# A change to a kernel

A Trainium2 kernel in raw Bass. Each change is traced through the code before it is run; then its result is given, and at the end why.

## The inputs

From the reference program:

~~~python
D_MODEL = 1024
BATCH = 1
SEQ = 512
DEPTH = 4
N_MIXERS = 4
EPS = 1e-6
CONV_WIDTH = 1024
CONV_K = 3
FOX_HEADS = 8
FOX_HEAD_DIM = 128
FOX_WIDTH = FOX_HEADS * FOX_HEAD_DIM
Q_BLOCK = 128
GDN_HEADS = 8
GDN_HEAD_DIM = 128
GDN_WIDTH = GDN_HEADS * GDN_HEAD_DIM
GDN_CONV_K = 4
GDN_CHUNK = 64
SWA_HEADS = 16
SWA_KV_HEADS = 4
SWA_GROUP = SWA_HEADS // SWA_KV_HEADS
SWA_HEAD_DIM = 64
SWA_WIDTH = SWA_HEADS * SWA_HEAD_DIM
SWA_KV_WIDTH = SWA_KV_HEADS * SWA_HEAD_DIM
WINDOW = 128
ROPE_THETA = 10000.0
N_CONV_LAYERS = (DEPTH + 3) // 4
N_FOX_LAYERS = (DEPTH + 2) // 4
N_GDN_LAYERS = (DEPTH + 1) // 4
N_SWA_LAYERS = DEPTH // 4
DEPTH_2 = 1
N_MEM = 256
SB_HEADS = 8
SB_HEAD_DIM = 64
SB_WIDTH = SB_HEADS * SB_HEAD_DIM
ML_HEADS = 4
ML_HEAD_DIM = 128
ML_WIDTH = ML_HEADS * ML_HEAD_DIM
ML_CONV = 4
ML_CHUNK = 128
XA_HEADS = 4
XA_HEAD_DIM = 128
XA_WIDTH = XA_HEADS * XA_HEAD_DIM
N_BRANCH = 3
D_FF = 2816
FF_CONV = 3
IN_TOTAL = sum(IN_SIZES)
_drawn_inputs = setup_inputs
def setup_inputs(seed=0):
    out = dict(first_inputs(seed))
    for name, value in second_inputs(seed + 1).items():
        if name != "x":
            out[name + "_2"] = value
    return out
def setup_inputs(seed=0):
    import zlib
    import numpy as np
    out = dict(_drawn_inputs(seed))
    spreads = {}
    factors = {'swa_sinks': 8.0,
     'g_mix_2': 4.313,
     'ml_conv_b_2': 64.0,
     'ml_b_i_2': 200.0,
     'ml_g_out_2': 34.358,
     'g_mem_2': 8.0,
     'xa_g_q_2': 8.0,
     'xa_g_k_2': 8.0,
     'g_ffn_2': 13.55,
     'ff_conv_b_2': 27.482}
    for name, (base, spread) in spreads.items():
        noise = np.random.default_rng([zlib.crc32(name.encode()), seed]).standard_normal(out[name].shape)
        drawn = base * np.exp(spread * noise) if base else spread * noise
        out[name] = __import__('jax').numpy.asarray(drawn.astype(out[name].dtype))
    for name, factor in factors.items():
        out[name] = (out[name] * factor).astype(out[name].dtype)
    return out
~~~

## The kernel

This version passes the check below. Parts that the changes do not touch are left out, as marked.

~~~python
from contextlib import ExitStack
import numpy as np
import concourse.bass as bass
from concourse import mybir
P = 128
T = 512
D = 1024
NT = T // P
ND = D // P
MEM = 256
FOX_H = GDN_H = 8
ML_H = XA_H = 4
SWA_H, SWA_KV = 16, 4
SB_H = 8
HD = 64
# ... lines 16 to 19 left out
KU = 8
RAW, SPLIT, BANKS = 3, 3, 3
def stream():
    units, tiles = [], {}
    def tile(weight, i, kc, cols, operand, tokens=T, k0=0, tag=None):
        tiles[tag or (weight, i)] = len(tiles)
        for k in range(0, kc, KU):
            n = min(KU, kc - k)
            units.append((weight, i, k0 + k, n, cols, operand, tokens, k == 0, k + n == kc, len(tiles) - 1))
    def residual(weight):
        for i in range(ND):
            tile(weight, i, ND, P, "y")
    for j in range(ND):
        for part in (1, 2, 0, 3):
# ... lines 34 to 37 left out
        for part in range(4):
# ... lines 39 to 43 left out
        for part in range(4):
# ... lines 45 to 47 left out
        tile("swa_w_in", i, ND, P, "xw3")
    for j in range(ND):
        tile("swa_w_in", j, ND, P, "xw3")
        tile("swa_w_in", 12 + j, ND, P, "xw3")
# ... lines 52 to 57 left out
        for part in range(4):
            tile("w_ml", part * ML_H + h, ND, P, "xw4")
    for j in range(SB_H // 2):
        for part in range(3):
# ... lines 62 to 81 left out
UNITS, TILES = stream()
# ... lines 83 to 88 left out
COL = {}
for _n, _k in COL_NAMES:
    COL[_n] = sum(k for _, k in COL_NAMES[:len(COL)])
NCOL = sum(k for _, k in COL_NAMES)
# ... lines 93 to 101 stand in the diff
    p, f = np.arange(P)[:, None], np.arange(P)[None, :]
    m = {"ident": p == f, "ones": p >= 0 * f, "mean_d": (p >= 0 * f) / D, "mean_h": (p >= 0 * f) / P,
         "upper_incl": f >= p, "upper": f > p, "neg_lower_incl": -1.0 * (f <= p), "neg_ones": -1.0 * (p >= 0 * f),
         "causal_add": np.where(f <= p, 0, NEG), "window_add": np.where(f > p, 0, NEG)}
    half = HD // 2
    rot = np.zeros((P, P))
    for o in range(P):
        lo = o % HD < half
        rot[o + half if lo else o - half, o] = -1.0 if lo else 1.0
    m["rot"] = rot
    for g in range(2):
        dup = 1.0 * (p == g * HD + f % HD)
# ... lines 114 to 123 left out
def inv_freq():
    half = HD // 2
    freq = (np.float32(10000.0) ** (-np.arange(half, dtype=np.float32) / np.float32(half))).astype(np.float32)
    return np.ascontiguousarray(freq[np.arange(P) % half][:, None])
def block_program(nc, a, out):
    f32, f32r, i32 = mybir.dt.float32, mybir.dt.float32r, mybir.dt.int32
    ALU, ACT, AX = mybir.AluOpType, mybir.ActivationFunctionType, mybir.AxisListType
    mult, add, sub, mx, mn = ALU.mult, ALU.add, ALU.subtract, ALU.max, ALU.min
    with ExitStack() as ctx:
        def sb(name, shape, dt=f32):
            return ctx.enter_context(nc.sbuf_tensor(name, shape, dt))
        sems = {}
        def s(name):
            if name not in sems:
                sems[name] = ctx.enter_context(nc.semaphore(name))
            return sems[name]
        x = sb("x", [P, ND, T])
        xw_hi, xw_lo = sb("xw_hi", [P, ND, T], f32r), sb("xw_lo", [P, ND, T], f32r)
        y_hi, y_lo = sb("y_hi", [P, 8, T], f32r), sb("y_lo", [P, 8, T], f32r)
# ... lines 143 to 146 left out
        w_hi, w_lo = sb("w_hi", [P, SPLIT, KU * P], f32r), sb("w_lo", [P, SPLIT, KU * P], f32r)
        rstd = sb("rstd", [P, T])
        cols, mats = sb("cols", [P, NCOL]), sb("mats", [P, len(MATS), P])
        rows = sb("rows", [8, len(ROW_NAMES)])
        freq, sinks = sb("freq", [P, 1]), sb("sinks", [P, SWA_H])
        v_tmp, sq = sb("v_tmp", [P, T]), sb("sq", [P, 3, T])
        ARENA = 12560
        arena = sb("arena", [P, ARENA])
        ps_lin = ctx.enter_context(nc.psum_tensor("ps_lin", [P, BANKS, T], f32))
        ps_att = ctx.enter_context(nc.psum_tensor("ps_att", [P, 4, T], f32))
        ps_aux = ctx.enter_context(nc.psum_tensor("ps_aux", [P, T], f32))
        operands = {"y": (y_hi, y_lo), "merged": (xw_hi, xw_lo), "u": (y_hi, y_lo)}
        def carve():
            at = [0]
            def take(*shape):
                n = int(np.prod(shape))
                view = arena[:, at[0]:at[0] + n]
                at[0] += n
                assert at[0] <= ARENA, at[0]
                if len(shape) == 2:
                    view = view.rearrange("p (a b) -> p a b", a=shape[0])
                if len(shape) == 3:
                    view = view.rearrange("p (a b c) -> p a b c", a=shape[0], b=shape[1])
                return view
# ... lines 171 to 173 left out
        def mat(name):
            return mats[:, MAT[name], :]
# ... lines 176 to 180 left out
        def blk(ap, i, n=1):
            return ap[:, i * P:(i + n) * P]
        FOX_HD = ML_HD = XA_HD = P
        GDN_SCALE = P ** -0.5
        SWA_BASE = [0, P, 0, 2 * P]
        MAGIC = 1.5 * 2.0 ** 23
        TWO_PI = [2 * np.pi, 6.28125, float(np.float32(0.0019350051879882812)), 2 * np.pi - 6.28125 - 0.0019350051879882812]
        PI_F = float(np.nextafter(np.float32(np.pi), np.float32(0)))
# ... lines 189 to 191 left out
        A = carve()
        conv = dict(c=A(T), u=A(2 + T), t=A(T), b=A(T), z=A(T), s=A(T))
        A = carve()
        fox = dict(q=A(2, T), k=A(2, T), v=A(2, T), z=A(2, T), L=A(NT, T), PT=A(NT, T), cb=A(T), vt=A(NT, P),
                   c=A(T), ab=A(T), r1=A(T), ones=A(T), st=A(3, NT))
        A = carve()
        gdn = dict(q=A(2, T), k=A(2, T), v=A(2, T), z=A(2, T), kb=A(T), qd=A(2, T), DT=A(T), LT=A(T), Tm=A(T), U=A(T),
                   QK=A(T), eG=A(2, T), kd=A(T), beta=A(T), g=A(T), u=A(3 + T), t=A(T), n=A(T),
                   S=A(P), cols=A(4, NT, 8), ea=A(1))
        gdn.update(be=gdn["kb"], el=gdn["qd"][:, 0, :], r1=gdn["DT"], r2=gdn["LT"], r3=gdn["kd"], ones=gdn["QK"],
# ... lines 202 to 210 stand in the diff
        kv_end = 2 * ND * MEM
        mem_k, mem_v = mk[:, 0:XA_H, :], mk[:, XA_H:2 * XA_H, :]
        A = carve()
        A(2 * XA_H * MEM)
        ml = dict(q=A(2, T), k=A(2, T), v=A(T), o=A(2, T), u=A(3 + T), t=A(T), m=A(T), nm=A(T), M=A(T), em=A(T),
                  rn=A(T), den=A(T), t2=A(T), ST=A(W4), vt=A(NT, P), gc=A(NT, 4))
        ml.update(g=ml["t2"], ones=ml["rn"], r1=ml["den"])
        A = carve()
# ... lines 219 to 223 left out
        A = carve()
        A(2 * XA_H * MEM)
        xa = dict(q=A(4, T), L=A(NT, MEM), PT=A(2, T), n=A(T), st=A(3, NT))
        mg = dict(m=A(ND, T), sg=A(2, T), t=A(T))
        A = carve()
        ff = dict(v=A(2 + T), g=A(2 + T), tv=A(T), tg=A(2, T), s=A(2, T))
        A = carve()
        A(2 * XA_H * MEM)
        xf = A(ND, T)
        def tile_of(weight, i):
            return TILES[(weight, i)]
        def bank_read(t):
            return s(f"evacuated{t % BANKS}")
        def reads(t):
            return t // BANKS + 1
        GDN_FILL = {"tok": 4, "squares": 4, "A": 5, "U0": 3}
        BRANCHES = ("w_sb_out_2", "w_ml_out_2", "w_xa_out_2")
        NORM_COL = [("norm_w", 0), ("norm_w", ND), ("norm_w", 2 * ND), ("norm_w", 3 * ND), ("g_mix_2", 0), ("g_ffn_2", 0)]
# ... lines 242 to 244 left out
        def _(sp):
            def weights(n):
                w, i, k0, kc, c = UNITS[n][:5]
                sp.dma_start(raw[:, n % RAW, 0:kc * c], a[w][i][:, k0 * c:(k0 + kc) * c]).then_inc(s(f"w_raw{n % RAW}"), 16)
# ... lines 249 to 266 left out
        def _(pool):
# ... lines 268 to 274 left out
        def _(dve):
            count = {}
            def made(name):
                count[name] = count.get(name, 0) + 1
                return count[name]
            def step(ins):
                ins.then_inc(s("dve_step"), 1)
                dve.wait_ge(s("dve_step"), made("dve_step"))
            def tt(o, p, q, op):
                return dve.tensor_tensor(o, p, q, op)
            def ts(o, p, a1, op0, a2=None, op1=None):
                return dve.tensor_scalar(o, p, a1, a2, op0, op1) if op1 else dve.tensor_scalar(o, p, a1, None, op0)
            def stt(o, p, sc, q, op0, op1):
                return dve.scalar_tensor_tensor(o, p, sc, q, op0, op1)
            lo_done = [0]
            def subtract(n):
                kc, c = UNITS[n][3], UNITS[n][4]
                dve.wait_ge(s("w_rounded"), n + 1)
                tt(w_lo[:, n % SPLIT, 0:kc * c], raw[:, n % RAW, 0:kc * c], w_hi[:, n % SPLIT, 0:kc * c].bitcast(f32), sub).then_inc(s("w_split"), 1)
                lo_done[0] = n + 1
            def weights(t):
                while lo_done[0] < min(LAST_UNIT[t] + SPLIT, len(UNITS)):
                    subtract(lo_done[0])
            def take(t, ahead=True):
                if ahead:
                    weights(t)
                assert lo_done[0] > LAST_UNIT[t]
                dve.wait_ge(s("unit_done"), LAST_UNIT[t] + 1)
                return ps_lin[:, t % BANKS, :], f"evacuated{t % BANKS}"
# ... lines 304 to 310 stand in the diff
                dve.wait_ge(s(ready), made(ready))
            def normed(m, norm):
                name, base = NORM_COL[norm]
                ts(xw_hi[:, m, :], x[:, m, :], col(name, base + m), mult).then_inc(s("x_ready"), 1)
                dve.wait_ge(s("x_ready"), made("x_ready"))
                stt(xw_lo[:, m, :], x[:, m, :], col(name, base + m), xw_hi[:, m, :].bitcast(f32), mult, sub).then_inc(s("xw_ready"), 1)
                dve.wait_ge(s("xw_ready"), made("xw_ready"))
            def add_square(k, m):
                if k and m:
                    dve.wait_ge(s("sq_ready"), ND * k + m + 1)
                    tt(sq[:, 0, :], sq[:, 0, :], sq[:, 1 + m % 2, :], add).then_inc(s("sq_added"), 1)
                    dve.wait_ge(s("sq_added"), made("sq_added"))
            def residual(tiles, norm, beside=None):
# ... lines 324 to 330 stand in the diff
                        add_square(norm if norm < 4 else 6, m - 1)
                    if beside:
                        beside(m)
                add_square(norm if norm < 4 else 6, ND - 1)
            def conv_taps(t, u, taps, weight, stride, j, bias=None, signal=None):
# ... lines 336 to 392 left out
                        step(dve.tensor_reduce(st[:, 0, i:i + 1], F["L"][:, i, 0:n], AX.X, mx))
# ... lines 394 to 409 left out
                        dve.tensor_copy(F["PT"][:, j, j * P:], ps_att[:, j, j * P:]).then_inc(s("fox_pt_dve"), 1)
# ... lines 411 to 539 left out
                            dve.tensor_copy(F["S"], ps_aux[:, 0:P]).then_inc(s("gdn_state"), 1)
# ... lines 541 to 576 left out
            def mem_normed(m):
                if m == 0:
                    dve.wait_ge(s("mem_sq"), 4)
                    for n in (4, 2, 1):
                        tt(mem_sq[:, 0:n * MEM], mem_sq[:, 0:n * MEM], mem_sq[:, n * MEM:2 * n * MEM], add).then_inc(s("mem_added"), 1)
# ... lines 582 to 601 stand in the diff
                for g in range(2):
                    dve.wait_ge(s("swa_kdup"), 2 * kt + g + 1)
                    step(tt(F["k"][:, 2 * kt + g, :], ps_att[:, 2 * g, :], F["cos"], mult))
                    step(tt(F["qr"], ps_att[:, 2 * g + 1, :], F["sin"], mult))
# ... lines 606 to 673 stand in the diff
                    add_square(4, m - 1)
            add_square(4, ND - 1)
            dve.wait_ge(s("rstd_mem"), 1)
            def memory(i):
                evac(tile_of("w_mem_kv_2", i), (mem_k if i < XA_H else mem_v)[:, i % XA_H, :], tokens=MEM, scale=rstd_mem)
# ... lines 679 to 761 left out
            def sb_sums(n):
                W = F["W"][n % 4]
# ... lines 764 to 783 left out
                dve.tensor_copy(v_tmp[:], ps_aux[:]).then_inc(s("head_out"), 1)
# ... lines 785 to 791 left out
            for n in range(SB_H):
                j, even = n // 2, n % 2 == 0
                more = j < SB_H // 2 - 1
                if more:
                    sb_tile(0 if even else 2, j + 1)
                if even:
# ... lines 798 to 800 left out
                    src = ps_aux[:].rearrange("p (b c) -> p b c", b=NT)
                    for half in range(2):
                        d = slice(half * HD, (half + 1) * HD)
                        dve.tensor_copy(F["vp"][:, half, :, d], src[:, :, d]).then_inc(s("sb_v"), 1)
# ... lines 805 to 818 left out
            def gate_in(n):
                evac(tile_of("w_gate", n), mg["sg"][:, n % 2, :])
            def gate_out(n):
                b, m = n // ND, n % ND
                dve.wait_ge(s("gate_tanh"), n + 1)
# ... lines 824 to 830 stand in the diff
                dve.wait_ge(s("xa_qrn"), h + 1)
                stt(F["q"][:, h, :], F["q"][:, h, :], col("xa_g_q_2"), F["n"], mult, mult).then_inc(s("xa_q"), 1)
                dve.wait_ge(s("xa_q"), made("xa_q"))
            xa_norm_q(0)
            for h in range(XA_H):
                st = F["st"]
                for g in range(2):
                    dve.wait_ge(s("sm_scores"), SCORES["xa"] + 2 * h + g + 1)
                    last = dve.tensor_reduce(st[:, 0, 2 * g:2 * g + 2], ps_att[:, g, :].rearrange("p (a b) -> p a b", a=2), AX.X, mx)
                step(last)
                ts(st[:, 0, :], st[:, 0, :], -(XA_HD ** -0.5), mult).then_inc(s("sm_max"), 1)
                dve.wait_ge(s("sm_max"), made("sm_max"))
# ... lines 843 to 845 left out
                dve.wait_ge(s("sm_exp"), SM["xa"] + h + 1)
                step(dve.reciprocal(st[:, 2, :], st[:, 1, :]))
                tt(F["L"], F["L"], st[:, 2, :].unsqueeze(2).to_broadcast([P, NT, MEM]), mult).then_inc(s("sm_p"), 1)
                dve.wait_ge(s("sm_p"), made("sm_p"))
# ... lines 850 to 852 left out
                    dve.tensor_copy(F["PT"][:, b, :], ps_att[:, 2 + b, :]).then_inc(s("xa_pt"), 1)
# ... lines 854 to 856 left out
                dve.wait_ge(s("sm_out"), 16 + h + 1)
                dve.tensor_copy(v_tmp[:], ps_aux[:]).then_inc(s("head_out"), 1)
                dve.wait_ge(s("head_out"), made("head_out"))
# ... lines 860 to 870 left out
            step(dve.memset(F["g"][:, 0:2], 0.0))
            dve.wait_ge(s("rstd_ready"), 7)
            def down(g):
# ... lines 874 to 880 stand in the diff
                evac(tile_of("w_up_2", NF + c), F["g"][:, 2:2 + T])
                conv_taps(F["tg"][:, c % 2, :], F["g"], 3, "ff_conv_w_2", 2 * NF, NF + c, bias=col("ff_conv_b_2", NF + c), signal="ff_gate")
                dve.wait_ge(s("ff_silu"), c + 1)
                step(tt(v_tmp[:], F["tv"], F["s"][:, c % 2, :], mult))
# ... lines 885 to 889 left out
        def _(act):
            count = {}
            def made(name):
                count[name] = count.get(name, 0) + 1
                return count[name]
# ... lines 895 to 897 left out
            def activation(o, i, func, **k):
                if func in table and table[func] != loaded[0]:
                    loaded[0] = table[func]
                    act.preload_act_table_set(loaded[0])
                return act.activation(o, i, func, **k)
            def use(func):
                if table[func] != loaded[0]:
                    loaded[0] = table[func]
                    act.preload_act_table_set(loaded[0])
            def step(ins):
                ins.then_inc(s("act_step"), 1)
                act.wait_ge(s("act_step"), made("act_step"))
# ... lines 910 to 1065 left out
            for r in range(GDN_H + 1):
# ... lines 1067 to 1078 left out
                    gdn_head(r - 1, fill)
                while done < 4 * ND:
                    fill(1)
                for _ in pieces:
# ... lines 1083 to 1111 stand in the diff
                    for pairs in range(2):
# ... lines 1113 to 1118 stand in the diff
            F = ml
            R4 = slice(0, 4)
            act.wait_ge(s("softplus_in"), 3)
            step(activation(F["em"][R4, :], F["r1"][R4, :], ACT.Abs))
            step(activation(F["em"][R4, :], F["em"][R4, :], ACT.Exp, scale=-1.0))
            activation(F["em"][R4, :], F["em"][R4, :], ACT.Ln, bias=1.0).then_inc(s("softplus_out"), 1)
            act.wait_ge(s("softplus_out"), made("softplus_out"))
            act.wait_ge(bank_read(tile_of("w_mem_kv_2", XA_H - 1)), reads(tile_of("w_mem_kv_2", XA_H - 1)))
            activation(sq[:, 0:2, :].rearrange("p a b -> p (a b)"), mem_k.rearrange("p a b -> p (a b)"), ACT.Square).then_inc(s("xa_ksq"), 1)
# ... lines 1128 to 1130 left out
            for r in range(ML_H + 1):
                h = r - 1
                for part in range(4):
                    if h >= 0:
                        if part == 0:
                            act.wait_ge(s("ml_bc"), h + 1)
                            activation(F["M"], ps_aux[:], ACT.Copy).then_inc(s("ml_M"), 1)
# ... lines 1138 to 1225 left out
        def _(pe):
            waited = {}
            def need(name, n):
                if n > waited.get(name, 0):
                    pe.wait_ge(s(name), n)
                    waited[name] = n
            at = [0, 0]
            y_layer = {"conv_w_out": 0, "fox_w_out": 1, "gdn_w_out": 2, "swa_w_out": 3}
            def project(chunks):
                for _ in range(chunks):
                    n, k = at
                    weight, i, k0, kc, c, operand, tokens, first, last, t = UNITS[n]
                    slot, bank, kk = n % SPLIT, t % BANKS, k0 + k
                    if k == 0:
                        need("w_split", n + 1)
                        if first and t >= BANKS:
                            need(f"evacuated{bank}", reads(t - BANKS))
                    if operand.startswith("xw"):
                        need("xw_ready", ND * int(operand[2:]) + kk + 1)
                        hi, lo = xw_hi[:, kk, :], xw_lo[:, kk, :]
                    elif operand == "mem":
                        need("mem_ready", kk + 1)
                        hi, lo = (z[:, (kk % 2) * MEM:(kk % 2 + 1) * MEM] for z in y_at(8 + kk // 2))
                    else:
                        base = {"w_ml_out_2": 4, "w_xa_out_2": 8}.get(operand, 0)
                        ready = {"w_sb_out_2": ("sb_y", kk + 1), "w_ml_out_2": ("ml_y", kk + 1), "w_xa_out_2": ("xa_y", kk + 1),
                                 "merged": ("merged", kk + 1), "u": ("u_ready", kk + 1)}.get(operand)
                        need(*(ready or ("y_ready", ND * y_layer[weight] + kk + 1)))
                        hi, lo = y_at((base + kk) % 12)
                    wh, wl = w_hi[:, slot, k * c:(k + 1) * c], w_lo[:, slot, k * c:(k + 1) * c]
                    o = ps_lin[0:c, bank, 0:tokens]
                    pe.matmul(o, wh, hi, start=first and k == 0, stop=False)
                    pe.matmul(o, wh, lo, start=False, stop=False)
                    ins = pe.matmul(o, wl, hi, start=False, stop=last and k == kc - 1)
# ... lines 1260 to 1265 stand in the diff
                    while at[0] < len(UNITS) and UNITS[at[0]][9] == t:
                        project(1)
            aux_reader = [("rstd_ready", 1)]
            def aux(reader, n):
                last, aux_reader[0] = aux_reader[0], (reader, n)
                return s(last[0]), last[1]
            def mm(o, l, r, start=True, stop=True):
                return pe.matmul(o, l, r, start=start, stop=stop)
            def tr(o, i, n=P):
                return pe.transpose(o, i, mat("ident")[0:n, 0:n])
            def spread(o, rws, n, h):
                return mm(o, mat("ident")[0:n, h:h + 1].to_broadcast([n, P]), rws[0:n, :])
            def sum_squares(k):
                pe.wait_ge(*aux("rstd_ready", k + 1))
                pe.wait_ge(s("sq_added"), (ND - 1) * k)
                mm(ps_aux[:], mat("mean_d"), sq[:, 0, :]).then_inc(s("ss_done"), 1)
# ... lines 1282 to 1286 left out
            def first_tile(t, k):
                need("w_split", t + 1)
                need("xw_ready", k + 1)
                wh, wl = w_hi[:, t, k * P:(k + 1) * P], w_lo[:, t, k * P:(k + 1) * P]
# ... lines 1291 to 1380 left out
            def gdn_head(h, fill):
                q_, k_, v_ = (F[n][:, h % 2, :] for n in "qkv")
                X, Y, Z, V = (ps_att[:, i, :] for i in range(4))
# ... lines 1384 to 1483 left out
            pe.wait_ge(*aux("rstd_mem", 1))
            pe.wait_ge(s("mem_added"), 3)
            mm(ps_aux[:, 0:MEM], mat("mean_d"), mem_sq[:, 0:MEM]).then_inc(s("mem_ss"), 1)
# ... lines 1487 to 1489 left out
            for kt in range(2):
                t = tile_of("swa_w_in", 8 + kt)
                pe.wait_ge(bank_read(t), reads(t))
                pe.wait_ge(s("gdn_o"), GDN_H)
                pe.wait_ge(s("gdn_nw"), GDN_H)
                pe.wait_ge(s("swa_k"), 2 * kt)
                for g in range(2):
                    mm(ps_att[:, 2 * g, :], mat(f"dup{g}"), F["q"])
                    mm(ps_att[:, 2 * g + 1, :], mat(f"duprot{g}"), F["q"]).then_inc(s("swa_kdup"), 1)
# ... lines 1499 to 1505 stand in the diff
                        last.then_inc(s("v_turned"), 1)
                tile()
            def swa_rotate(j):
# ... lines 1509 to 1557 stand in the diff
            sum_squares(5)
            tile(2)
            F = ml
            EARLY = 3
            tile(EARLY)
            pe.wait_ge(s("rows_ready"), 2)
            pe.wait_ge(*aux("columns", 2))
# ... lines 1565 to 1569 left out
            for g in range(2):
                mm(ps_att[:, g, :], mat("mean_h"), sq[:, g, :]).then_inc(s("xa_kss"), 1)
            pe.wait_ge(bank_read(tile_of("w_mem_kv_2", 2 * XA_H - 1)), reads(tile_of("w_mem_kv_2", 2 * XA_H - 1)))
            pe.wait_ge(bank_read(tile_of("w_mem_kv_2", 2 * XA_H - 2)), reads(tile_of("w_mem_kv_2", 2 * XA_H - 2)))
# ... lines 1574 to 1648 left out
            for n in range(SB_H):
                j, even = n // 2, n % 2 == 0
                more = j < SB_H // 2 - 1
# ... lines 1652 to 1654 left out
                if even:
# ... lines 1656 to 1661 left out
                    last.then_inc(s("v_turned"), 1)
# ... lines 1663 to 1668 left out
            def xa_squares(h):
                pe.wait_ge(*aux("xa_qrn", h + 1))
                pe.wait_ge(s("xa_qsq"), h + 1)
                mm(ps_aux[:], mat("mean_h"), sq[:, h % 3, :]).then_inc(s("xa_qss"), 1)
            xa_squares(0)
            tile()
            for h in range(XA_H):
                pe.wait_ge(s("xa_q"), h + 1)
                for i in range(NT):
                    last = mm(ps_att[:, i // 2, (i % 2) * MEM:(i % 2 + 1) * MEM], blk(F["q"][:, h, :], i), mem_k[:, h, :])
                    if i % 2:
                        last.then_inc(s("sm_scores"), 1)
# ... lines 1681 to 1687 stand in the diff
                        last = tr(blk(ps_att[:, 2 + b, :], i), F["L"][:, i, b * P:(b + 1) * P])
                    last.then_inc(s("sm_turned"), 1)
                tile(2)
                pe.wait_ge(s("xa_pt"), 2 * (h + 1))
                pe.wait_ge(*aux("head_out", h + 21))
                for b in range(2):
                    last = mm(ps_aux[:], blk(mem_v[:, h, :], b), F["PT"][:, b, :], not b, bool(b))
                last.then_inc(s("sm_out"), 1)
# ... lines 1696 to 1706 left out
def kernel(**inputs):
# ... lines 1708 to 1710 left out
    fox, gdn, win = i["fox_w_in"][0], i["gdn_w_in"][0], i["w_in_2"][0]
    at = np.cumsum([0, 512, 512, 512, 512, 512, 512, 512, 4, 4, 512, 3072])
# ... lines 1713 to 1736 left out
~~~

## The check

Each version is built for the chip and then run in the instruction-level simulator with its race detector on. The run must end, and the outputs must be finite and agree with the reference within bounds. A version can fail by a data race, a semaphore race, a deadlock, NaN or inf, wrong values, a read of memory that it has not written, or a refusal by the build. The simulator fills memory that was never written with NaN and refuses most reads of bytes that still belong to an earlier tile.

## Change 1, to the kernel above

~~~diff
--- before.py
+++ after.py
@@ -93,9 +93,10 @@
 ROW_NAMES = ["fox_b_f", "gdn_a_log", "gdn_dt_bias", "ml_b_i_2", "ml_b_f_2"]
 SM = {"fox": 0, "swa": 32, "xa": 48}
 SCORES = {"fox": 0, "swa": 32, "xa": 64}
+SCALED = {"fox": 0, "swa": 32, "xa": 40}
 VT = {"fox": 0, "swa": 8, "xa": 10, "ml": 12, "sb": 16}
 MATS = ["ident", "ones", "mean_d", "mean_h", "upper_incl", "upper", "neg_lower_incl", "neg_ones",
-        "causal_add", "window_add", "rot"] + [f"dup{g}" for g in range(2)] + [f"duprot{g}" for g in range(2)] \
+        "window_add", "causal_add", "rot"] + [f"dup{g}" for g in range(2)] + [f"duprot{g}" for g in range(2)] \
     + ["before", "pairs0", "pairs12", "pairs34", "pairs56"]
 MAT = {n: i for i, n in enumerate(MATS)}
 def constants():
@@ -202,9 +203,9 @@
                    nwT=gdn["LT"], vn=gdn["Tm"], X=[None] + [spare[:, i, :] for i in range(6)], kbg=spare[:, 6, :], vb=spare[:, 7, :])
         mem_sq = arena[:, 0:ND * MEM]
         A = carve()
-        swa = dict(k=A(4, T), vp=A(4, 2, NT * P), cos=A(T), sin=A(T), q=A(T), qr=A(T), z=A(2, T), L0=A(NT, 2 * P),
+        swa = dict(k=A(4, T), v=A(2, T), cos=A(T), sin=A(T), q=A(T), qr=A(T), z=A(3, T), L=[A(NT, 2 * P) for _ in range(3)],
                    PT=A(2, 2 * NT - 1, P), st=A(8, NT), s2=v_tmp[:])
-        swa["L"] = [swa["L0"], sq[:, 1:3, :].rearrange("p a (b c) -> p (a b) c", b=2)]
+        swa["L"].append(sq[:, 1:3, :].rearrange("p a (b c) -> p (a b) c", b=2))
         A = carve()
         mk = A(2 * ND, MEM)
         memx = spare[:, 4:8, :].rearrange("p a (c t) -> p (a c) t", t=MEM)
@@ -304,7 +305,7 @@
             def evac(t, dst, n=P, tokens=T, scale=None, ahead=True):
                 ps, freed = take(t, ahead)
                 tt(dst, ps[0:n, 0:tokens], (rstd if scale is None else scale)[0:n, 0:tokens], mult).then_inc(s(freed), 1)
-                dve.wait_ge(s(freed), made(freed))
+                dve.wait_ge(s(freed), reads(t))
             def split(src, hi, lo, ready):
                 step(dve.tensor_copy(hi, src))
                 tt(lo, src, hi.bitcast(f32), sub).then_inc(s(ready), 1)
@@ -324,7 +325,7 @@
                 for m in range(ND):
                     ps, freed = take(tiles[m])
                     tt(x[:, m, :], x[:, m, :], ps, add).then_inc(s(freed), 1)
-                    dve.wait_ge(s(freed), made(freed))
+                    dve.wait_ge(s(freed), reads(tiles[m]))
                     if norm is not None:
                         normed(m, norm)
                     if m and norm is not None:
@@ -582,20 +583,33 @@
                         dve.wait_ge(s("mem_added"), made("mem_added"))
                 step(ts(memv[0][:, m, :], memx[:, m, :], col("g_mem_2", m), mult))
                 stt(memv[1][:, m, :], memx[:, m, :], col("g_mem_2", m), memv[0][:, m, :].bitcast(f32), mult, sub).then_inc(s("mem_ready"), 1)
-            residual([tile_of("gdn_w_out", m) for m in range(ND)], 3, mem_normed)
+            def swa_angles():
+                F = swa
+                pos, ang, kk, rr = F["q"], F["qr"], F["s2"], F["sin"]
+                dve.wait_ge(s("pos_in"), 16)
+                step(dve.tensor_copy(ang, pos.bitcast(i32)))
+                step(ts(ang, ang, freq[:], mult))
+                yield
+                step(ts(kk, ang, 1.0 / TWO_PI[0], mult, MAGIC, add))
+                step(ts(kk, kk, -MAGIC, add))
+                for part in TWO_PI[1:]:
+                    yield
+                    step(stt(ang, kk, -part, ang, mult, add))
+                yield
+                ts(rr, ang, PI_F, mn, -PI_F, mx).then_inc(s("swa_angle"), 1)
+                dve.wait_ge(s("swa_angle"), made("swa_angle"))
+            angles = swa_angles()
+            def beside(m):
+                mem_normed(m)
+                if m:
+                    next(angles, None)
+            residual([tile_of("gdn_w_out", m) for m in range(ND)], 3, beside)
+            for _ in angles:
+                pass
             F = swa
+            for L in F["L"]:
+                step(dve.memset(L[:, 0, 0:P], 0.0))
             dve.wait_ge(s("rstd_ready"), 4)
-            dve.wait_ge(s("pos_in"), 16)
-            pos, ang, kk, rr = F["q"], F["qr"], F["s2"], F["sin"]
-            step(dve.tensor_copy(ang, pos.bitcast(i32)))
-            step(ts(ang, ang, freq[:], mult))
-            step(ts(kk, ang, 1.0 / TWO_PI[0], mult, MAGIC, add))
-            step(ts(kk, kk, -MAGIC, add))
-            for part in TWO_PI[1:]:
-                step(stt(ang, kk, -part, ang, mult, add))
-            ts(rr, ang, PI_F, mn, -PI_F, mx).then_inc(s("swa_angle"), 1)
-            dve.wait_ge(s("swa_angle"), made("swa_angle"))
-            step(dve.memset(F["vp"].rearrange("p a b c -> p (a b c)"), 0.0))
             dve.wait_ge(s("swa_sin"), 2)
             for kt in range(2):
                 evac(tile_of("swa_w_in", 8 + kt), F["q"], )
@@ -606,68 +620,74 @@
                     tt(F["k"][:, 2 * kt + g, :], F["k"][:, 2 * kt + g, :], F["qr"], add).then_inc(s("swa_k"), 1)
                     dve.wait_ge(s("swa_k"), made("swa_k"))
             for vt in range(2):
+                if vt:
+                    dve.wait_ge(s("v_turned"), VT["swa"] + vt)
                 evac(tile_of("swa_w_in", 10 + vt), F["q"])
-                dve.wait_ge(s("v_turned"), VT["swa"] + vt + 1)
-                for g in range(2):
-                    src = ps_aux[:].rearrange("p (b c) -> p b c", b=NT)[:, :, g * HD:(g + 1) * HD]
-                    for half in range(2):
-                        dst = F["vp"][:, 2 * vt + g, half, :].rearrange("p (b c) -> p b c", b=NT)
-                        dve.tensor_copy(dst[:, :, half * HD:(half + 1) * HD], src).then_inc(s("swa_v"), 1)
-                        dve.wait_ge(s("swa_v"), made("swa_v"))
-            for half in range(2):
-                step(dve.memset(F["L"][half][:, 0, 0:P], 0.0))
+            step(tt(F["cos"], F["cos"], rstd[:], mult))
+            step(tt(F["sin"], F["sin"], rstd[:], mult))
+            dve.wait_ge(s("v_turned"), VT["swa"] + 2)
+            def swa_query(j):
+                ps, _ = take(tile_of("swa_w_in", j))
+                tt(F["q"], ps, F["cos"], mult).then_inc(s("swa_qcos"), 1)
+                dve.wait_ge(s("swa_qcos"), j + 1)
             def swa_rope(j):
                 dve.wait_ge(s("swa_qrot"), j + 1)
-                step(tt(F["q"], F["qr"], F["cos"], mult))
                 step(tt(F["s2"], ps_aux[:], F["sin"], mult))
                 tt(F["q"], F["q"], F["s2"], add).then_inc(s("swa_q"), 1)
                 dve.wait_ge(s("swa_q"), made("swa_q"))
+            def swa_masked(j, half):
+                n, L, st = 2 * j + half, F["L"][2 * half + j % 2], F["st"][:, 4 * half:4 * half + 4, :]
+                masks = mats[:, MAT["window_add"]:MAT["window_add"] + 2, :].rearrange("p a b -> p (a b)")
+                if j > 1:
+                    dve.wait_ge(s("sm_turned"), SCORES["swa"] + 4 * (j - 1))
+                dve.wait_ge(s("sm_scores"), SCORES["swa"] + 4 * j + half + 1)
+                stt(L[:, 0, P:], ps_att[:, 2 * half, 0:P], HD ** -0.5, mat("causal_add"), mult, add)
+                stt(L[:, 1, :], ps_att[:, 2 * half, P:3 * P], HD ** -0.5, masks, mult, add)
+                dve.wait_ge(s("sm_scores"), SCORES["swa"] + 4 * j + 2 + half + 1)
+                step(stt(L[:, 2:4, :], ps_att[:, 2 * half + 1, :].rearrange("p (a b) -> p a b", a=2), HD ** -0.5,
+                         masks.unsqueeze(1).to_broadcast([P, 2, 2 * P]), mult, add))
+                dve.tensor_reduce(st[:, 0, 0:1], L[:, 0, P:], AX.X, mx)
+                step(dve.tensor_reduce(st[:, 0, 1:], L[:, 1:, :], AX.X, mx))
+                ts(st[:, 0, :], st[:, 0, :], sinks[:, n:n + 1], mx, -1.0, mult).then_inc(s("sm_max"), 1)
+                dve.wait_ge(s("sm_max"), made("sm_max"))
+            def swa_sums(j, half):
+                st = F["st"][:, 4 * half:4 * half + 4, :]
+                dve.wait_ge(s("sm_exp"), SM["swa"] + 2 * j + half + 1)
+                step(tt(st[:, 1, :], st[:, 1, :], st[:, 2, :], add))
+                dve.reciprocal(st[:, 3, :], st[:, 1, :]).then_inc(s("swa_recip"), 1)
+                dve.wait_ge(s("swa_recip"), made("swa_recip"))
+                if half == 0:
+                    L = F["L"][j % 2]
+                    tt(L, L, st[:, 3, :].unsqueeze(2).to_broadcast([P, NT, 2 * P]), mult).then_inc(s("sm_p"), 1)
+                    dve.wait_ge(s("sm_p"), made("sm_p"))
             def swa_out(j):
                 dve.wait_ge(s("sm_out"), 8 + j + 1)
                 dve.wait_ge(s("z_silu"), j + 25)
-                tt(v_tmp[:], ps_aux[:], F["z"][:, j % 2, :], mult).then_inc(s("head_out"), 1)
+                tt(v_tmp[:], ps_aux[:], F["z"][:, j % 3, :], mult).then_inc(s("head_out"), 1)
                 dve.wait_ge(s("head_out"), made("head_out"))
                 split(v_tmp[:], y_hi[:, j, :], y_lo[:, j, :], "y_ready")
-            evac(tile_of("swa_w_in", 0), F["qr"])
+            swa_query(0)
             swa_rope(0)
             evac(tile_of("swa_w_in", 12), F["z"][:, 0, :])
             for j in range(ND):
                 for half in range(2):
-                    n, L, st = 2 * j + half, F["L"][half], F["st"][:, 4 * half:4 * half + 4, :]
-                    if j:
-                        dve.wait_ge(s("sm_turned"), SCORES["swa"] + 2 * (n - 1))
-                    for i in range(NT):
-                        dve.wait_ge(s("sm_scores"), SCORES["swa"] + 2 * n + i // 2 + 1)
-                        ps, base = ps_att[:, 2 * half + i // 2, :], SWA_BASE[i]
-                        if i:
-                            stt(L[:, i, 0:P], ps[:, base:base + P], HD ** -0.5, mat("window_add"), mult, add)
-                            base += P
-                        last = stt(L[:, i, P:2 * P], ps[:, base:base + P], HD ** -0.5, mat("causal_add"), mult, add)
-                    step(last)
-                    dve.tensor_reduce(st[:, 0, 0:1], L[:, 0, P:], AX.X, mx)
-                    step(dve.tensor_reduce(st[:, 0, 1:], L[:, 1:, :], AX.X, mx))
-                    ts(st[:, 0, :], st[:, 0, :], sinks[:, n:n + 1], mx, -1.0, mult).then_inc(s("sm_max"), 1)
-                    dve.wait_ge(s("sm_max"), made("sm_max"))
-                if j:
-                    swa_out(j - 1)
+                    swa_masked(j, half)
+                if j > 1:
+                    swa_out(j - 2)
                 if j < ND - 1:
-                    evac(tile_of("swa_w_in", j + 1), F["qr"])
-                for half in range(2):
-                    n, L, st = 2 * j + half, F["L"][half], F["st"][:, 4 * half:4 * half + 4, :]
-                    dve.wait_ge(s("sm_exp"), SM["swa"] + n + 1)
-                    step(tt(st[:, 1, :], st[:, 1, :], st[:, 2, :], add))
-                    step(dve.reciprocal(st[:, 3, :], st[:, 1, :]))
-                    tt(L, L, st[:, 3, :].unsqueeze(2).to_broadcast([P, NT, 2 * P]), mult).then_inc(s("sm_p"), 1)
-                    dve.wait_ge(s("sm_p"), made("sm_p"))
-                    if j < ND - 1 and half == 0:
-                        swa_rope(j + 1)
+                    swa_query(j + 1)
+                swa_sums(j, 0)
+                swa_sums(j, 1)
                 if j < ND - 1:
-                    evac(tile_of("swa_w_in", 13 + j), F["z"][:, (j + 1) % 2, :])
+                    swa_rope(j + 1)
+                    evac(tile_of("swa_w_in", 13 + j), F["z"][:, (j + 1) % 3, :])
+            weights(tile_of("swa_w_out", 0))
+            swa_out(ND - 2)
             swa_out(ND - 1)
             for m in range(ND):
                 ps, freed = take(tile_of("swa_w_out", m))
                 tt(x[:, m, :], x[:, m, :], ps, add).then_inc(s(freed), 1)
-                dve.wait_ge(s(freed), made(freed))
+                dve.wait_ge(s(freed), reads(tile_of("swa_w_out", m)))
                 ts(xf[:, m, :], x[:, m, :], col("final_norm_w", m), mult).then_inc(s("x_ready"), 1)
                 dve.wait_ge(s("x_ready"), made("x_ready"))
                 if m:
@@ -824,7 +844,7 @@
                 ps, freed = take(tile_of(BRANCHES[b], m))
                 dst = mg["m"][:, m, :] if b == 0 else mg["t"]
                 stt(dst, mg["sg"][:, n % 2, :], 1.0, ps, add, mult).then_inc(s(freed), 1)
-                dve.wait_ge(s(freed), made(freed))
+                dve.wait_ge(s(freed), reads(tile_of(BRANCHES[b], m)))
                 if b:
                     step(tt(mg["m"][:, m, :], mg["m"][:, m, :], mg["t"], add))
             def xa_norm_q(h):
@@ -874,7 +894,7 @@
                 for m in range(ND):
                     ps, freed = take(TILES[("down", g, m)])
                     tt(x[:, m, :], x[:, m, :], ps, add).then_inc(s(freed), 1)
-                    dve.wait_ge(s(freed), made(freed))
+                    dve.wait_ge(s(freed), reads(TILES[("down", g, m)]))
             for c in range(NF):
                 evac(tile_of("w_up_2", c), F["v"][:, 2:2 + T])
                 conv_taps(F["tv"], F["v"], 3, "ff_conv_w_2", 2 * NF, c, bias=col("ff_conv_b_2", c))
@@ -1083,29 +1103,29 @@
                     pass
             act.dma_start(memx.rearrange("p a b -> p (a b)"), a["mem"]).then_inc(s("mem_in"), 16)
             gdn_rms(GDN_H - 1)
+            act.dma_start(swa["q"].bitcast(i32), a["positions"]).then_inc(s("pos_in"), 16)
             act.wait_ge(s("mem_in"), 16)
             for m in range(4):
                 act.activation(mem_sq[:, m * T:(m + 1) * T], memx[:, 2 * m:2 * m + 2, :].rearrange("p a b -> p (a b)"), ACT.Square).then_inc(s("mem_sq"), 1)
             norm([tile_of("gdn_w_out", m) for m in range(ND)])
             F = swa
-            act.dma_start(F["q"].bitcast(i32), a["positions"]).then_inc(s("pos_in"), 16)
             act.wait_ge(s("swa_angle"), 1)
             step(activation(F["cos"], F["sin"], ACT.Abs))
             activation(F["cos"], F["cos"], ACT.Sin, scale=-1.0, bias=float(np.pi / 2)).then_inc(s("swa_sin"), 1)
             act.wait_ge(s("swa_sin"), made("swa_sin"))
             activation(F["sin"], F["sin"], ACT.Sin).then_inc(s("swa_sin"), 1)
-            act.wait_ge(s("swa_sin"), made("swa_sin"))
-            for j in range(ND):
+            for vt in range(2):
+                act.wait_ge(s("v_turned"), VT["swa"] + vt + 1)
+                activation(F["v"][:, vt, :], ps_aux[:], ACT.Copy).then_inc(s("swa_v"), 1)
+            def swa_raw(j):
+                t = tile_of("swa_w_in", j)
+                act.wait_ge(s("swa_qcos"), j + 1)
+                activation(F["qr"], ps_lin[:, t % BANKS, :], ACT.Copy).then_inc(bank_read(t), 1)
+            def swa_silu(j):
+                use(ACT.Silu)
                 act.wait_ge(bank_read(tile_of("swa_w_in", 12 + j)), reads(tile_of("swa_w_in", 12 + j)))
-                activation(F["z"][:, j % 2, :], F["z"][:, j % 2, :], ACT.Silu).then_inc(s("z_silu"), 1)
-                act.wait_ge(s("z_silu"), made("z_silu"))
-                for half in range(2):
-                    n, L, st = 2 * j + half, F["L"][half], F["st"][:, 4 * half:4 * half + 4, :]
-                    act.wait_ge(s("sm_max"), SM["swa"] + n + 1)
-                    activation(L[:, 0, P:], L[:, 0, P:], ACT.Exp, bias=st[:, 0, 0:1], accum_out=st[:, 1, 0:1])
-                    for i in range(1, NT):
-                        activation(L[:, i, :], L[:, i, :], ACT.Exp, bias=st[:, 0, i:i + 1], accum_out=st[:, 1, i:i + 1])
-                    activation(st[:, 2, :], st[:, 0, :], ACT.Exp, bias=sinks[:, n:n + 1]).then_inc(s("sm_exp"), 1)
+                activation(F["z"][:, j % 3, :], F["z"][:, j % 3, :], ACT.Silu).then_inc(s("z_silu"), 1)
+            def swa_turned(j):
                 if j:
                     act.wait_ge(s("sm_out"), 8 + j)
                 for half in range(2):
@@ -1113,6 +1133,30 @@
                         act.wait_ge(s("sm_turned"), SCORES["swa"] + 2 * (2 * j + half) + pairs + 1)
                         b0, nb = (0, 3) if pairs == 0 else (3, 4)
                         activation(F["PT"][:, half, b0:b0 + nb, :].rearrange("p b c -> p (b c)"), ps_att[:, 2 * half + pairs, 0:nb * P], ACT.Copy).then_inc(s("swa_pt"), 1)
+            swa_raw(0)
+            swa_silu(0)
+            for j in range(ND):
+                use(ACT.Exp)
+                for half in range(2):
+                    n, L, st = 2 * j + half, F["L"][2 * half + j % 2], F["st"][:, 4 * half:4 * half + 4, :]
+                    act.wait_ge(s("sm_max"), SM["swa"] + n + 1)
+                    activation(L[:, 0, P:], L[:, 0, P:], ACT.Exp, bias=st[:, 0, 0:1], accum_out=st[:, 1, 0:1])
+                    for i in range(1, NT):
+                        activation(L[:, i, :], L[:, i, :], ACT.Exp, bias=st[:, 0, i:i + 1], accum_out=st[:, 1, i:i + 1])
+                    activation(st[:, 2, :], st[:, 0, :], ACT.Exp, bias=sinks[:, n:n + 1]).then_inc(s("sm_exp"), 1)
+                if j < ND - 1:
+                    swa_raw(j + 1)
+                if j:
+                    swa_turned(j - 1)
+                L, st = F["L"][2 + j % 2], F["st"][:, 4:8, :]
+                act.wait_ge(s("swa_recip"), 2 * j + 2)
+                activation(L[:, 0, P:], L[:, 0, P:], ACT.Copy, scale=st[:, 3, 0:1])
+                for i in range(1, NT):
+                    last = activation(L[:, i, :], L[:, i, :], ACT.Copy, scale=st[:, 3, i:i + 1])
+                last.then_inc(s("swa_p1"), 1)
+                if j < ND - 1:
+                    swa_silu(j + 1)
+            swa_turned(ND - 1)
             act.wait_ge(s("swa_pt"), 4 * ND)
             norm([tile_of("swa_w_out", m) for m in range(ND)])
             norm()
@@ -1260,6 +1304,24 @@
                     if k == kc - 1:
                         ins.then_inc(s("unit_done"), 1)
                     at[:] = (n, k + 1) if k < kc - 1 else (n + 1, 0)
+            def three(k0, k1):
+                n0 = at[0]
+                for k in range(k0, k1):
+                    for n in range(n0, n0 + BANKS):
+                        weight, i, _, kc, c, operand, tokens, first, last, t = UNITS[n]
+                        if k == 0:
+                            need("w_split", n + 1)
+                            need(f"evacuated{t % BANKS}", reads(t - BANKS))
+                        need("y_ready", ND * y_layer[weight] + k + 1)
+                        wh, wl = w_hi[:, n % SPLIT, k * c:(k + 1) * c], w_lo[:, n % SPLIT, k * c:(k + 1) * c]
+                        o = ps_lin[0:c, t % BANKS, 0:tokens]
+                        pe.matmul(o, wh, y_hi[:, k, :], start=k == 0, stop=False)
+                        pe.matmul(o, wh, y_lo[:, k, :], start=False, stop=False)
+                        ins = pe.matmul(o, wl, y_hi[:, k, :], start=False, stop=k == kc - 1)
+                        if k == kc - 1:
+                            ins.then_inc(s("unit_done"), 1)
+                if k1 == ND:
+                    at[:] = (n0 + BANKS, 0)
             def tile(n=1):
                 for _ in range(n):
                     t = UNITS[at[0]][9]
@@ -1499,7 +1561,7 @@
                 tile()
             for vt in range(2):
                 pe.wait_ge(bank_read(tile_of("swa_w_in", 10 + vt)), reads(tile_of("swa_w_in", 10 + vt)))
-                pe.wait_ge(*aux("swa_v", 4 * (vt + 1)))
+                pe.wait_ge(*aux("swa_v", vt + 1))
                 for i in range(NT):
                     last = tr(blk(ps_aux, i), blk(F["q"], i))
                     if i == NT - 1:
@@ -1509,49 +1571,66 @@
                 pe.wait_ge(bank_read(tile_of("swa_w_in", j)), reads(tile_of("swa_w_in", j)))
                 pe.wait_ge(*aux("swa_q", j + 1))
                 mm(ps_aux[:], mat("rot"), F["qr"]).then_inc(s("swa_qrot"), 1)
+            def swa_scores(j):
+                pe.wait_ge(s("swa_q"), j + 1)
+                if j:
+                    pe.wait_ge(s("swa_pt"), 4 * (j - 1))
+                else:
+                    pe.wait_ge(s("swa_k"), 4)
+                for i in range(NT):
+                    lo = max(0, i - 1)
+                    for half in range(2):
+                        d = slice(half * HD, (half + 1) * HD)
+                        last = mm(ps_att[:, 2 * half + i // 2, SWA_BASE[i]:SWA_BASE[i] + (i + 1 - lo) * P],
+                                  blk(F["q"][d, :], i), F["k"][d, j // 2, lo * P:(i + 1) * P])
+                        if i % 2:
+                            last.then_inc(s("sm_scores"), 1)
+            def swa_turn(j, more):
+                pe.wait_ge(s("sm_max"), SM["swa"] + min(2 * j + 4, 2 * ND))
+                for half in range(2):
+                    if half:
+                        pe.wait_ge(s("swa_p1"), j + 1)
+                    else:
+                        pe.wait_ge(s("sm_p"), SCALED["swa"] + j + 1)
+                    for i in range(NT):
+                        ps, base = ps_att[:, 2 * half + i // 2, :], SWA_BASE[i]
+                        for part in range(0 if i else 1, 2):
+                            last = tr(ps[:, base:base + P], F["L"][2 * half + j % 2][:, i, part * P:(part + 1) * P])
+                            if i % 2 and part:
+                                last.then_inc(s("sm_turned"), 1)
+                            base += P
             def swa_pv(j):
                 pe.wait_ge(*aux("head_out", j + 9))
                 pe.wait_ge(s("swa_pt"), 4 * (j + 1))
                 for i in range(NT):
-                    steps = [(half, b) for half in range(2) for b in ((i - 1, i) if i else (0,))]
-                    for k, (half, b) in enumerate(steps):
+                    blocks = (i - 1, i) if i else (0,)
+                    for k, b in enumerate(blocks):
                         piece = 0 if i == 0 else 2 * i - 1 + (b == i)
-                        last = mm(blk(ps_aux, i), blk(F["vp"][:, j // 2, half, :], b), F["PT"][:, half, piece, :], k == 0, k == len(steps) - 1)
-                        if i == NT - 1 and k == len(steps) - 1:
-                            last.then_inc(s("sm_out"), 1)
+                        kv = b * P + j // 2 % 2 * HD
+                        for half in range(2):
+                            last = mm(ps_aux[half * HD:(half + 1) * HD, i * P:(i + 1) * P], F["v"][:, j // 4, kv:kv + HD], F["PT"][:, half, piece, :],
+                                      k == 0, k == len(blocks) - 1)
+                last.then_inc(s("sm_out"), 1)
             swa_rotate(0)
             for j in range(ND):
-                pe.wait_ge(s("swa_q"), j + 1)
-                for half in range(2):
-                    d = slice(half * HD, (half + 1) * HD)
-                    kj = F["k"][d, j // 2, :]
-                    if j:
-                        pe.wait_ge(s("swa_pt"), 2 * (2 * (j - 1) + half + 1))
-                    else:
-                        pe.wait_ge(s("swa_k"), 4)
-                    for i in range(NT):
-                        lo = max(0, i - 1)
-                        last = mm(ps_att[:, 2 * half + i // 2, SWA_BASE[i]:SWA_BASE[i] + (i + 1 - lo) * P], blk(F["q"][d, :], i), kj[:, lo * P:(i + 1) * P])
-                        if i % 2:
-                            last.then_inc(s("sm_scores"), 1)
+                swa_scores(j)
+                if j < ND - 1:
+                    tile()
+                if j:
+                    swa_turn(j - 1, True)
+                if j < ND - 1:
+                    project(ND // 2)
+                    swa_rotate(j + 1)
+                    project(ND // 2)
                 if j:
                     swa_pv(j - 1)
-                if j < ND - 1:
-                    tile()
-                for half in range(2):
-                    pe.wait_ge(s("sm_p"), SM["swa"] + 2 * j + half + 1)
-                    for i in range(NT):
-                        ps, base = ps_att[:, 2 * half + i // 2, :], SWA_BASE[i]
-                        for part in range(0 if i else 1, 2):
-                            last = tr(ps[:, base:base + P], F["L"][half][:, i, part * P:(part + 1) * P])
-                            if i % 2 and part:
-                                last.then_inc(s("sm_turned"), 1)
-                            base += P
-                    if j < ND - 1 and half == 0:
-                        swa_rotate(j + 1)
-                        tile()
+            three(0, 5)
+            swa_turn(ND - 1, False)
+            three(5, 6)
             swa_pv(ND - 1)
-            tile(ND)
+            three(6, 7)
+            three(7, ND)
+            tile(ND - BANKS)
             tile(2)
             sum_squares(4)
             tile(ND - 2)
@@ -1681,7 +1760,7 @@
                 if h < XA_H - 1:
                     xa_squares(h + 1)
                 tile(2)
-                pe.wait_ge(s("sm_p"), SM["xa"] + h + 1)
+                pe.wait_ge(s("sm_p"), SCALED["xa"] + h + 1)
                 pe.wait_ge(s("xa_pt"), 2 * h)
                 for b in range(2):
                     for i in range(NT):
~~~

### Trace

1. Hunks in order.
 - Constants: `SCALED` is added; `window_add` and `causal_add` swap places in `MATS`.
 - Arena: swa loses `vp`; gains `v=A(2,T)`, z with 3 slots, and three arena `L` plus the `sq[:, 1:3]` view.
 - DVE waits on `evacuated{b}`: `made(freed)` becomes `reads(t)`, in evac, residual, swa_w_out, gate_out and down.
 - Angle steps become a generator beside the gdn residual; the L memsets move before `rstd_ready`.
 - DVE swa: cos and sin times rstd; `swa_query`, `swa_masked`, `swa_sums`.
 - ACT: the positions DMA is earlier; it copies v and qr, scales half 1 (`swa_p1`), and runs `swa_turned` a head late.
 - PE: `three`, `swa_scores`, `swa_turn`, `swa_pv` in two partition halves; xa uses `SCALED`.

2. Masks. `masks` starts at `MAT["window_add"]` and spans two matrices: window, then causal. For i=1 the bank holds columns P:3P, lower block window and upper block causal. For i=2,3 the bases 0 and 2P fill 512 columns, matching `L[:, 2:4, :]` of 2 x 256. Block i=0 takes causal only. Each stt has one PSUM and one SBUF input, which is legal.

3. Space. k 0..2048, v ..3072, cos ..3584, sin ..4096, q ..4608, qr ..5120, z ..6656, L ..9728, PT (1792) ..11520, st (32) ..11552. ARENA is 12560, so it fits.

4. Does early work hit live gdn data? Positions land on 4096..4608, gdn `kb`, after `gdn_rms(GDN_H - 1)`. That function's waits are left out. Its input is the last head's output, and PE matmuls complete in order. ACT already writes `mem_sq` over gdn q and k at that same point. ang goes to qd slot 0, rr to z slot 1; DVE writes them only after `gdn_w_out` tiles, which need all y of head 7. No printed line shows a later reader.

5. Angle generator: six resumptions finish it (two steps; kk twice; three parts; the final ts), against m=1..7. At m=1 it waits `pos_in` 16; ACT issues that DMA before waiting for `mem_in`, so no cycle. `swa_angle` is raised before ACT leaves its wait.

6. Memset of L[3] writes `sq[:, 1, 0:128]`. `add_square(3, 7)` has waited `sq_ready` 32 and its own add, so both slots are finished; PE's sum reads `sq[:, 0, :]`. Clean. The zero block stays zero under the scale, and turn skips it for i=0.

7. `evacuated{b}` now has two incrementers. For tile t the value is t//3+1. PE writes t only after `reads(t - BANKS)`; DVE takes t after `unit_done`; ACT increments for query tiles after `swa_qcos`. Increments on one bank are therefore chained, and a DVE wait at `reads(t)` can be met only by t's own. The old `made` count would miss ACT's eight; all printed users were changed.

8. v. PE turns vt=0 after evac of tile 10, `v_turned` 11 overall; ACT copies it, `swa_v` 1. DVE waits `VT["swa"] + 1` before refilling q. vt=1 on PE waits `swa_v` 1; `swa_rotate(0)` waits 2, so `swa_pv` finds v written. DVE waits `v_turned` 12 before `swa_query(0)` overwrites q.

9. Rope. q = raw * cos * rstd; the rotation of raw qr is multiplied by sin * rstd. K used cos before the scaling and was already scaled in evac. ACT reads the ps_lin bank only after `swa_qcos` j+1, so the two readers do not collide. qr is overwritten for j+1 after DVE's `swa_rope(j)` saw `swa_qrot` j+1. Closed.

10. ps_att. `swa_scores(1)` waits only `swa_pt` 0; could it overwrite unread scores 0? It also waits `swa_q` 2, made after both `swa_masked(0, ...)`. For j=3 it waits `swa_pt` 8, all of head 1. `swa_turn(2)` waits `sm_max` 32+8, the reads of head 3's scores. The last turn waits 32+16. Score signals run half 0, half 1, half 0, half 1: 1,2,3,4, matching `half + 1` and `2 + half + 1`.

11. L slots `2 * half + j % 2`. At j=2 DVE waits `sm_turned` 32+4, head 0 completely turned. j=7 waits 32+24, head 5. ACT's half 1 copy waits `swa_recip` 2j+2, which itself follows `sm_exp`, so its read after its own Exp is covered by a semaphore. PE waits `swa_p1` j+1. Row 3 of st is rewritten only after the next `sm_exp`, later in ACT's FIFO. z slot (j+1)%3 is last read by `swa_out(j-2)`, earlier on DVE.

12. Counts. `sm_p`: 32 before, 8 here, 40 for xa, as `SCALED`. `sm_scores` and `sm_exp` stay 32 and 16. `sm_out` 8+j, `head_out` j+9 unchanged.

13. Deadlock, j=1. PE: scores 1, tile 2, turn 0 (`sm_max` 36, `sm_p` 33, `swa_p1` 1), four chunks, rotate 2, four chunks, pv 0. ACT: exp 1, raw 2 (DVE query 2, needing tile 2), turned 0, scale 1, silu 2. DVE: masked 1, query 2, sums 1, rope 2, evac. rotate 2 needs raw 2, which precedes turned 0. silu 2 needs evac of tile 14, after rotate. pv 0 waits `swa_q` 3 from rope 2. rotate 3 later waits `head_out` 9, from `swa_out(0)`, placed before query 3. No cycle. The tile calls before the loop, partly left out, must already have issued tile 12, since the old rotate 1 needed tile 1 from one call.

14. Tail. After j=6 PE has issued tiles 7 and 19, so `three` starts at swa_w_out 0 with three slots and banks. It needs `w_split` for the third; DVE's `weights(tile_of("swa_w_out", 0))` covers LAST+2, before `swa_out(6)`. DVE reaches it needing scores 7, pv 5 and ACT's exp 7. Chunks 0..4 need y 0..4, chunk 5 `swa_out(5)` in DVE's iteration 7. pv 7 waits `head_out` 15, chunk 6 y 6, chunk 7 y 7. `tile(ND - BANKS)` finishes the eight.

15. `swa_pv`. Outputs sit at partitions 0:64 and 64:128, each with a 64-column stationary slice. Head j uses KV head j//2: vt j//4, offset (j//2 % 2)*64, right. Does a start erase the other half's partial sum? The Trainium skill's PSUM page limits the clearing to the quadrants written, and here they are disjoint. A later column block's start clears only finished blocks' bits. Output at partition 64 is a legal column tile. ACT.Copy with a [P,1] scale fits the instruction's operands.

16. Nothing followed reached a fault. The riskiest new access is scores of the next head written to ps_att while the previous head is unturned; `pe.wait_ge(s("sm_max"), SM["swa"] + min(2 * j + 4, 2 * ND))` closes it. What remains is the left-out end of `gdn_rms` and unseen `made(freed)` users. The forecast is a pass.

Verdict before the run: it passes the check (chance of passing: 80 in 100).

### Result

The version passed the check. It also gave the right result on a Trainium2 chip.

## Why change 1 passed

A near version failed with a data race:

~~~text
RaceCondition: Single-core race (core 0)
READ(x) without proper synchronization with prior op WRITE(x) which is DVE instruction #1310, but this READ is only synchronized with DVE instructions through #1309.
Prior Instruction I-4807 : DVE TensorTensor wait:S[unit_done]>=144 out=[dt.float32@x_set:[[4096, 128], [1, 512]]] in=[dt.float32@x_set:[[4096, 128], [1, 512]], dt.float32@ps_lin_set+1024:[[1536, 128], [1, 512]]] op=AluOpType.add  update:S[evacuated2]++1
[cut]
~~~

From that version to this one:

~~~diff
--- before.py
+++ after.py
@@ -306,5 +306,5 @@
                 ps, freed = take(t, ahead)
                 tt(dst, ps[0:n, 0:tokens], (rstd if scale is None else scale)[0:n, 0:tokens], mult).then_inc(s(freed), 1)
-                dve.wait_ge(s(freed), made(freed))
+                dve.wait_ge(s(freed), reads(t))
             def split(src, hi, lo, ready):
                 step(dve.tensor_copy(hi, src))
@@ -326,5 +326,5 @@
                     ps, freed = take(tiles[m])
                     tt(x[:, m, :], x[:, m, :], ps, add).then_inc(s(freed), 1)
-                    dve.wait_ge(s(freed), made(freed))
+                    dve.wait_ge(s(freed), reads(tiles[m]))
                     if norm is not None:
                         normed(m, norm)
@@ -688,5 +688,5 @@
                 ps, freed = take(tile_of("swa_w_out", m))
                 tt(x[:, m, :], x[:, m, :], ps, add).then_inc(s(freed), 1)
-                dve.wait_ge(s(freed), made(freed))
+                dve.wait_ge(s(freed), reads(tile_of("swa_w_out", m)))
                 ts(xf[:, m, :], x[:, m, :], col("final_norm_w", m), mult).then_inc(s("x_ready"), 1)
                 dve.wait_ge(s("x_ready"), made("x_ready"))
@@ -845,5 +845,5 @@
                 dst = mg["m"][:, m, :] if b == 0 else mg["t"]
                 stt(dst, mg["sg"][:, n % 2, :], 1.0, ps, add, mult).then_inc(s(freed), 1)
-                dve.wait_ge(s(freed), made(freed))
+                dve.wait_ge(s(freed), reads(tile_of(BRANCHES[b], m)))
                 if b:
                     step(tt(mg["m"][:, m, :], mg["m"][:, m, :], mg["t"], add))
@@ -895,5 +895,5 @@
                     ps, freed = take(TILES[("down", g, m)])
                     tt(x[:, m, :], x[:, m, :], ps, add).then_inc(s(freed), 1)
-                    dve.wait_ge(s(freed), made(freed))
+                    dve.wait_ge(s(freed), reads(TILES[("down", g, m)]))
             for c in range(NF):
                 evac(tile_of("w_up_2", c), F["v"][:, 2:2 + T])
~~~

The easiest place to break is the completion wait that DVE makes on its own bank semaphore. `swa_raw` now raises `bank_read(t)` from ACT for query tiles 0 to 7, while DVE's `made(freed)` counts only DVE's increments. Eight ACT increments over three banks leave that count two or three low on each, so a later wait of this kind is already met by older increments.

The near version kept `made(freed)`. Its message names a DVE add into `x` from bank 2 with `evacuated2++`, and a READ of `x` synchronized only through DVE #1309, one short of the write #1310. The reader is not named; likely it is the `ts` on `x[:, m, :]` in the `swa_w_out` loop.

`reads(t)`, which is `t // BANKS + 1`, counts every tile of the bank whoever evacuates it. PE refills a bank only after `need(f"evacuated{bank}", reads(t - BANKS))`, so the value can be reached only by tile t's own increment.

The deciding rule is in the message and in the Trainium skill's VectorE page: DVE program order does not make a same-engine read-after-write safe, so the consumer needs an explicit drain or a wait that cannot be met before its producer has completed. The count itself comes from the code. This version also gave the right result on the chip; the near version on a chip is not run.

The trace in hindsight. The forecast was right. Step 7 decided it: it found two incrementers on `evacuated{b}`, that "The old `made` count would miss ACT's eight", and that `reads(t)` is met only by the tile's own increment. The near version's message confirms that.

Step 8 gives two counts wrongly: with `VT["swa"]` at 8, `v_turned` is 9 after the turn of vt=0, not 11, and DVE waits for 10 before `swa_query(0)`, not 12. The order it describes holds, so the forecast is not affected. Step 4 rested on the left-out waits of `gdn_rms`, and step 13 on partly left-out tile calls inferred from the old order of `swa_rotate(1)`. Step 7 covered only the printed users of `made(freed)`. The pass in the simulator settles, for that run, that neither the early positions load nor the tile order races or hangs there.

To carry over. When a second engine starts incrementing a semaphore that another engine also waits on for its own completion, check that every such wait counts all increments, as `reads(t)` does, and not only the waiter's own.
